# Rescheduling of the last routing tiles, the bias table and the static expert's remainder around the first expert

A Trainium2 kernel in Tile, reviewed for correctness before it was run.

## The reference

~~~python
import math
import jax, jax.numpy as jnp
from jax import lax
import numpy as np
D_MODEL = 1024
BATCH = 1
SEQ = 1024
DEPTH = 1
MIX_WIDTH = D_MODEL
CONV_WIDTH = MIX_WIDTH // 2
FFT_WIDTH = MIX_WIDTH - CONV_WIDTH
GROUP_DIM = 64
CONV_HEADS = CONV_WIDTH // GROUP_DIM
FFT_GROUPS = FFT_WIDTH // GROUP_DIM
IN_PROJ_WIDTH = 3 * CONV_WIDTH + FFT_WIDTH
CONV_K = 3
MEM_LEN = 256
XATTN_HEADS = 4
XATTN_HEAD_DIM = D_MODEL // XATTN_HEADS
N_EXPERTS = 32
TOP_K = 4
D_EXPERT = D_MODEL
SWIGLU_LIMIT = 7.0
SWIGLU_ALPHA = 1.702
ROW_BLOCK = 128
EPS = 1e-5
kernel_name = "hymba_conv_fnet_xmem_moe_encoder"
def rmsnorm(x, g):
    xf = x.astype(jnp.float32)
    y = xf * lax.rsqrt(jnp.mean(xf * xf, axis=-1, keepdims=True) + EPS)
    return (y * g.astype(jnp.float32)).astype(x.dtype)
def short_conv3(u, w):
    up = jnp.pad(u, ((0, 0), (1, 1), (0, 0)))
    return w[0] * up[:, :-2] + w[1] * up[:, 1:-1] + w[2] * up[:, 2:]
def hybrid_mixer(h, w_in, conv_w, g_conv_out, g_fft_out, w_out):
    bsz, s, _ = h.shape
    z = h @ w_in
    b_gate = z[..., :CONV_WIDTH]
    c_gate = z[..., CONV_WIDTH:2 * CONV_WIDTH]
    v = z[..., 2 * CONV_WIDTH:3 * CONV_WIDTH]
    u = z[..., 3 * CONV_WIDTH:]
    y_conv = b_gate * short_conv3(c_gate * v, conv_w)
    uf = u.astype(jnp.float32).reshape(bsz, s, FFT_GROUPS, GROUP_DIM)
    y_fft = jnp.fft.fftn(uf, axes=(1, 3), norm="ortho").real
    y_fft = y_fft.reshape(bsz, s, FFT_WIDTH).astype(h.dtype)
    y = jnp.concatenate([rmsnorm(y_conv, g_conv_out), rmsnorm(y_fft, g_fft_out)], axis=-1)
    return y @ w_out
def memory_cross_attention(h, mem_n, w_q, w_k, w_v, w_o):
    bsz, s, d = h.shape
    m = mem_n.shape[1]
    q = (h @ w_q).reshape(bsz, s, XATTN_HEADS, XATTN_HEAD_DIM)
    k = (mem_n @ w_k).reshape(bsz, m, XATTN_HEADS, XATTN_HEAD_DIM)
    v = (mem_n @ w_v).reshape(bsz, m, XATTN_HEADS, XATTN_HEAD_DIM)
    scores = jnp.einsum('bshd,bmhd->bhsm', q, k).astype(jnp.float32) * (XATTN_HEAD_DIM ** -0.5)
    p = jax.nn.softmax(scores, axis=-1).astype(v.dtype)
    o = jnp.einsum('bhsm,bmhd->bshd', p, v).reshape(bsz, s, d)
    return o @ w_o
def moe_ffn(h, w_router, b_router, w_gate_up, b_gate_up, w_down, b_down):
    bsz, s, d = h.shape
    t = bsz * s
    hf = h.reshape(t, d)
    logits = (hf @ w_router).astype(jnp.float32) + b_router.astype(jnp.float32)
    top_v, top_i = lax.top_k(logits, TOP_K)
    top_w = jax.nn.softmax(top_v, axis=-1)
    n_assign = t * TOP_K
    flat_e = top_i.reshape(n_assign)
    flat_tok = jnp.repeat(jnp.arange(t, dtype=jnp.int32), TOP_K)
    flat_w = top_w.reshape(n_assign)
    order = jnp.argsort(flat_e)
    sorted_e = flat_e[order]
    counts = jnp.bincount(flat_e, length=N_EXPERTS)
    padded = ((counts + ROW_BLOCK - 1) // ROW_BLOCK) * ROW_BLOCK
    start = jnp.cumsum(counts) - counts
    pad_end = jnp.cumsum(padded)
    pad_start = pad_end - padded
    dest = pad_start[sorted_e] + jnp.arange(n_assign) - start[sorted_e]
    n_blocks = -(-n_assign // ROW_BLOCK) + N_EXPERTS
    n_rows = n_blocks * ROW_BLOCK
    row_tok = jnp.full((n_rows,), t, dtype=jnp.int32).at[dest].set(flat_tok[order])
    row_w = jnp.zeros((n_rows,), jnp.float32).at[dest].set(flat_w[order])
    block_e = jnp.minimum(
        jnp.searchsorted(pad_end, jnp.arange(n_blocks) * ROW_BLOCK, side='right'), N_EXPERTS - 1)
    h_pad = jnp.concatenate([hf, jnp.zeros((1, d), hf.dtype)], axis=0)
    xs = h_pad[row_tok].reshape(n_blocks, ROW_BLOCK, d)
    def expert_block(args):
        xb, e = args
        gu = xb @ w_gate_up[e] + b_gate_up[e]
        gate = jnp.minimum(gu[:, :D_EXPERT], SWIGLU_LIMIT)
        up = jnp.clip(gu[:, D_EXPERT:], -SWIGLU_LIMIT, SWIGLU_LIMIT)
        glu = gate * jax.nn.sigmoid(SWIGLU_ALPHA * gate)
        return ((up + 1.0) * glu) @ w_down[e] + b_down[e]
    out = lax.map(expert_block, (xs, block_e)).reshape(n_rows, d)
    y = jnp.zeros((t + 1, d), out.dtype).at[row_tok].add(out * row_w[:, None].astype(out.dtype))
    return y[:t].reshape(bsz, s, d)
def setup_inputs(seed: int = 0) -> dict:
    key = jax.random.key(seed)
    ks = jax.random.split(key, 24)
    f32 = jnp.float32
    def nrm(k, shape, scale):
        return jax.random.normal(k, shape, f32) * scale
    def gain(k, shape):
        return 1.0 + 0.02 * jax.random.normal(k, shape, f32)
    L = DEPTH
    return {
        "x": nrm(ks[0], (BATCH, SEQ, D_MODEL), 1.0),
        "mem": nrm(ks[1], (BATCH, MEM_LEN, D_MODEL), 1.0),
        "norm_mix": gain(ks[2], (L, D_MODEL)),
        "w_in": nrm(ks[3], (L, D_MODEL, IN_PROJ_WIDTH), D_MODEL ** -0.5),
        "conv_w": nrm(ks[4], (L, CONV_K, CONV_WIDTH), CONV_K ** -0.5),
        "g_conv_out": gain(ks[5], (L, CONV_WIDTH)),
        "g_fft_out": gain(ks[6], (L, FFT_WIDTH)),
        "w_out": nrm(ks[7], (L, MIX_WIDTH, D_MODEL), MIX_WIDTH ** -0.5),
        "norm_xattn": gain(ks[8], (L, D_MODEL)),
        "norm_mem": gain(ks[9], (L, D_MODEL)),
        "w_q": nrm(ks[10], (L, D_MODEL, D_MODEL), D_MODEL ** -0.5),
        "w_k": nrm(ks[11], (L, D_MODEL, D_MODEL), D_MODEL ** -0.5),
        "w_v": nrm(ks[12], (L, D_MODEL, D_MODEL), D_MODEL ** -0.5),
        "w_o": nrm(ks[13], (L, D_MODEL, D_MODEL), D_MODEL ** -0.5),
        "norm_ffn": gain(ks[14], (L, D_MODEL)),
        "w_router": nrm(ks[15], (L, D_MODEL, N_EXPERTS), D_MODEL ** -0.5),
        "b_router": nrm(ks[16], (L, N_EXPERTS), 0.01),
        "w_gate_up": nrm(ks[17], (L, N_EXPERTS, D_MODEL, 2 * D_EXPERT), D_MODEL ** -0.5),
        "b_gate_up": nrm(ks[18], (L, N_EXPERTS, 2 * D_EXPERT), 0.02),
        "w_down": nrm(ks[19], (L, N_EXPERTS, D_EXPERT, D_MODEL), D_EXPERT ** -0.5),
        "b_down": nrm(ks[20], (L, N_EXPERTS, D_MODEL), 0.02),
        "norm_final": gain(ks[21], (D_MODEL,)),
    }
def reference(x, mem, norm_mix, w_in, conv_w, g_conv_out, g_fft_out, w_out,
              norm_xattn, norm_mem, w_q, w_k, w_v, w_o, norm_ffn, w_router, b_router,
              w_gate_up, b_gate_up, w_down, b_down, norm_final):
    for l in range(DEPTH):
        h = rmsnorm(x, norm_mix[l])
        x = x + hybrid_mixer(h, w_in[l], conv_w[l], g_conv_out[l], g_fft_out[l], w_out[l])
        h = rmsnorm(x, norm_xattn[l])
        mem_n = rmsnorm(mem, norm_mem[l])
        x = x + memory_cross_attention(h, mem_n, w_q[l], w_k[l], w_v[l], w_o[l])
        h = rmsnorm(x, norm_ffn[l])
        x = x + moe_ffn(h, w_router[l], b_router[l], w_gate_up[l], b_gate_up[l], w_down[l], b_down[l])
    return rmsnorm(x, norm_final)
_drawn_inputs = setup_inputs
def setup_inputs(seed=0):
    import zlib
    import numpy as np
    out = dict(_drawn_inputs(seed))
    spreads = {}
    factors = {'norm_xattn': 6.783,
     'norm_mem': 4.567,
     'b_gate_up': 20.724,
     'b_down': 23.789,
     'norm_final': 7.56,
     'norm_ffn': 5.135,
     'b_router': 6.892}
    for name, (base, spread) in spreads.items():
        noise = np.random.default_rng([zlib.crc32(name.encode()), seed]).standard_normal(out[name].shape)
        drawn = base * np.exp(spread * noise) if base else spread * noise
        out[name] = __import__('jax').numpy.asarray(drawn.astype(out[name].dtype))
    for name, factor in factors.items():
        out[name] = (out[name] * factor).astype(out[name].dtype)
    return out
~~~

## The kernel before

This version passed the check below.

Parts that the change does not touch are left out, as marked.

~~~python
from contextlib import ExitStack
import numpy as np
import concourse.bass as bass
import concourse.tile as tile
from concourse import mybir
from concourse.bass import ds
from concourse._compat import with_exitstack
F32 = mybir.dt.float32
F32R = mybir.dt.float32r
BF16 = mybir.dt.bfloat16
I32 = mybir.dt.int32
U32 = mybir.dt.uint32
AF = mybir.ActivationFunctionType
ALU = mybir.AluOpType
AX = mybir.AxisListType
P = 128
S = 1024
D = 1024
KT = D // P
H2 = 512
HF = 256
NE = 32
ESTR = S + P
EPS = 1e-5
LIMIT = 7.0
RS = -8192.0
ALPHA = 1.702
SIGMOID_LIMIT = float(1.0 / (1.0 + np.exp(-ALPHA * LIMIT)))
N64 = 0
N32 = 17
STATIC = NE - 1
EARLY = 5
NBLK = 64
RAWS = 6
RAWS_WHOLE = 9
SLOTS = 18
BEYOND = 1
WHOLE_FIRST = 8
RAWS_FIRST = 3
WHOLE_LAST = 4
AHEAD_HEAVY = (7, 5, 7, 6, 7, 6, 5, 3, 5, 5, 6, 5, 6, 3, 3, 3, 3, 6, 1, 5, 3, 6, 6, 8)
AHEAD_LIGHT = (3, 8, 4, 5, 8, 5, 4, 1, 2, 5, 4, 5, 1, 2, 2, 2, 3, 1, 4, 1, 3, 4, 2, 2)
AHEAD_FIRST = (1, 5, 4, 4, 3, 3, 2, 3, 2, 4, 3, 5, 3, 3, 2, 4, 3, 4, 5, 5, 4, 4, 3, 4)
ON_DVE = ((8, 0),)
AHEAD_REM = (2, 3, 4, 5)
AHEAD_LOOP = (1, 5, 5, 6, 5, 5, 4, 5, 5, 7, 6, 7, 6, 4, 3, 6, 5, 6, 5, 6, 4, 5, 6, 5)
AHEAD_LAST = (1, 4, 3, 5, 4, 4, 3, 2, 2, 5, 4, 5, 4, 4, 3, 4, 3, 4, 3, 5, 4, 5, 4, 5)
REM = (2, 4, 0, 4, 4, 1)
PLACE_HEAVY = (13, 17, 19, 21)
PLACE_LIGHT = (13, 18, 20, 21)
PLACE_FIRST = (10, 17, 18, 21)
PLACE_LOOP = (13, 17, 21, 23)
PLACE_LAST = (11, 16, 0, 0)
KINDS = ("first", "heavy", "light", "loop", "last")
AHEAD = dict(zip(KINDS, (AHEAD_FIRST, AHEAD_HEAVY, AHEAD_LIGHT, AHEAD_LOOP, AHEAD_LAST)))
PLACE = dict(zip(KINDS, (PLACE_FIRST, PLACE_HEAVY, PLACE_LIGHT, PLACE_LOOP, PLACE_LAST)))
V_GMIX, V_GXA, V_GMEM, V_GFFN, V_GC, V_GF, V_CW = 0, 8, 16, 24, 32, 36, 40
C_ID, C_TRI, C_COS, C_SIN, C_ALT = 0, 128, 256, 384, 512
def rem_rows(r):
    if r < N64 or r == STATIC:
        return 64
    return 32 if r < N32 else 0
def rank_order():
    heavy, light = list(range(N32)), list(range(N32, STATIC))
    n, nl = len(heavy) + len(light), len(light)
    order = [STATIC]
    for i in range(n):
        order.append(light.pop(0) if (i + 1) * nl // n > i * nl // n else heavy.pop(0))
    return order
@with_exitstack
def kernel_body(ctx: ExitStack, tc: tile.TileContext, A, out, dbg=None):
    nc = tc.nc
    PS = bass.MemoryType.PSUM
    cp = ctx.enter_context(tc.tile_pool(name="cp", bufs=1))
    dp = ctx.enter_context(tc.tile_pool(name="dp", bufs=1, space=bass.MemoryType.DRAM))
    mp = ctx.enter_context(tc.tile_pool(name="mp", bufs=1))
    mmp = ctx.enter_context(tc.tile_pool(name="mmp", bufs=4, space=PS))
    tpp = ctx.enter_context(tc.tile_pool(name="tpp", bufs=2, space=PS))
    smp = ctx.enter_context(tc.tile_pool(name="smp", bufs=2, space=PS))
    ordered = ExitStack()
    ordered.enter_context(tc.manual_schedule())
    def mm_bank(name="mm"):
        return mmp.tile([P, H2], F32, name=name, tag="mm")
    def tp_bank(name="tp"):
        return tpp.tile([P, H2], F32, name=name, tag="tp")
    def sm_bank(name="sm"):
        return smp.tile([P, H2], F32, name=name, tag="sm")
    def s8(name, shape, dt=F32):
        return mp.tile(list(shape), dt, name=name, tag="s8", bufs=20)
    def s4(name, shape, dt=F32):
        return mp.tile(list(shape), dt, name=name, tag="s4", bufs=7)
    def t2(name, shape=(P, H2), dt=F32):
        return mp.tile(list(shape), dt, name=name, tag="t2", bufs=6)
    def small(name, shape, dt=F32, bufs=1):
        return mp.tile(list(shape), dt, name=name, bufs=bufs)
# ... lines 96 to 155 left out
    def rms_row(dg, dst):
        ps = sm_bank("rowps")[:, :dg.shape[-1]]
        nc.tensor.matmul(ps, ones, dg, start=True, stop=True)
        nc.scalar.activation(dst, ps, AF.Copy)
    def sq_acc(src, acc, first, eng=nc.vector):
        n = src.shape[-1]
        if first:
            nc.scalar.activation(acc, src, AF.Square)
        else:
# ... lines 165 to 167 left out
    acc_d = dp.tile([S + P, D], F32, name="acc_d")
    h_d = dp.tile([S + P, D], F32, name="h_d")
    x1_d = dp.tile([2, KT, P, H2], F32, name="x1_d")
    tab_d = dp.tile([NE * ESTR, 2], I32, name="tab_d")
    ov_d = dp.tile([NBLK, 2], I32, name="ov_d")
# ... lines 173 to 210 left out
    vec = cp.tile([P, 52], F32, name="vec")
    nc.scalar.dma_start(out=vec, in_=A["vec"])
    cst = cp.tile([P, 2 * P], F32, name="cst")
    ident = cst[:, C_ID:C_ID + P]
    ones = cp.tile([P, P], F32, name="ones")
    nc.vector.memset(ones, 1.0)
    nc.scalar.activation(ones[:, 0:1], ones[:, 0:1], AF.Copy)
    brt = cp.tile([P, NE], F32, name="brt")
    iot = cp.tile([P, NE], F32, name="iot")
    iote = cp.tile([P, NE], F32, name="iote")
    ioti = cp.tile([P, NE], I32, name="ioti")
    fold = cp.tile([P, NE], F32, name="fold")
    tri = cp.tile([P, P], BF16, name="tri")
    oneb = cp.tile([P, P], BF16, name="oneb")
    msum = cp.tile([P, NE], F32, name="msum")
    msb = cp.tile([P, NE], BF16, name="msb")
    tokid = cp.tile([P, 8], I32, name="tokid")
    eid = cp.tile([P, 8], F32, name="eid")
    jd = cp.tile([P, 2], F32, name="jd")
# ... lines 230 to 261 left out
    def u_out(ps, ct, h):
        nc.vector.tensor_tensor(uT[h][:, ct, :], ps, row1[:, h, :], op=ALU.mult)
    load_w(1, pieces=2, between=lambda q: load_x(0, q))
    load_w(2)
    load_x(1, 0)
# ... lines 267 to 308 left out
    AB = []
# ... lines 310 to 339 left out
    def fold_pe(ct):
        if not AB:
            AB.extend([[s8(f"ab{i}{q}", [P, 4, H2], F32R) for q in range(2)] for i in range(2)])
        th, tl = folds[ct][:, :4, :], folds[ct][:, 4:, :]
        for i in range(2):
# ... lines 345 to 351 left out
    def conv(ct, hooks, middle=None):
# ... lines 353 to 383 left out
        hooks[2]()
    def nothing():
        pass
    def fold_first():
# ... lines 388 to 390 left out
    def fold_next(ct):
        def go():
            fold_pe(ct)
            if ct < 3:
                fold_dve(ct + 1)
        return go
    dtab = []
    def dft_tables():
        dtab.extend([s8("dth", [P, 8, HF], F32R), s8("dtl", [P, 8, HF], F32R)])
        for i in range(4):
            raw = t2("dtr")
# ... lines 402 to 425 left out
    def mem_norm():
        mq = mem["q"]
        rms_row(mem["r"], mq[:, 1, :])
        for k in range(KT):
            nc.vector.scalar_tensor_tensor(mem_k(k), mem_k(k), vec[:, V_GMEM + k:V_GMEM + k + 1], mq[:, 1, :],
                                           op0=ALU.mult, op1=ALU.mult)
    conv(2, [nothing, dft_tables, load_mem])
    conv(3, [mem_squares, mem_rms, nothing], mem_norm)
    yfh = [s8(f"yfh{q}", [P, 2, S], F32R) for q in range(2)]
    yfl = [s8(f"yfl{q}", [P, 2, S], F32R) for q in range(2)]
# ... lines 436 to 561 left out
    def logit_scale(sums):
        rs = rms_cols(sums, D, 256.0)
        nrs = small("nrs", [P, 8])
        nc.vector.tensor_scalar(nrs, rs, -1.0, None, op0=ALU.mult)
        sc.extend([rs, nrs])
    pT, late = [], []
    def flush():
# ... lines 569 to 625 left out
    def split_v(t):
        if t == 5:
            vt.extend([s8("vth", [P, KT, HF], F32R), s8("vtl", [P, KT, HF], F32R)])
        if t >= 5 and t < 7:
            s = slice((t - 5) * 4, (t - 4) * 4)
            split(vT[:, s, :], vt[0][:, s, :], vt[1][:, s, :])
    sums = []
    M = scores_matrix(0, (catch_up, lambda: sums.append(sum_cols(row4))))
    logit_scale(sums[0])
    scores(0, M, lambda t: None)
    M = scores_matrix(1)
    scores(1, M, split_v)
    VW = []
# ... lines 639 to 670 left out
    def load_bias():
        bd.extend([s4("bdn", [3 * NE, D], F32R), s4("bdr", [3 * NE, D])])
        for i in range(3):
            nc.scalar.dma_start(out=bd[1][i * NE:(i + 1) * NE], in_=A["b_down"])
# ... lines 675 to 685 left out
    BT = []
    def tile_r(x2):
        ps = lt["ps"] = sm_bank("lgps")
        for k in range(2):
# ... lines 690 to 693 left out
    def tile_a(t, x2, c0):
        T = tiles[t]
# ... lines 696 to 699 left out
        for q in range(2):
            tb = tp_bank()
            for j in range(4):
                nc.tensor.transpose(tb[:, j * P:(j + 1) * P], x2(q * 4 + j)[:, tsl], ident)
            if (t, q) in ON_DVE:
                nc.vector.tensor_copy(T["xt"][:, q * H2:(q + 1) * H2], tb)
            else:
# ... lines 707 to 711 left out
    def tile_b(t):
        T = tiles[t]
# ... lines 714 to 725 left out
    def tile_o(t):
        T = tiles[t]
        w = T["w"]
        oh = T["oh"] = mp.tile([P, 4, NE], F32, name="oh", tag="oh", bufs=3)
# ... lines 730 to 737 left out
        ow = mp.tile([P, 4, NE], F32, name="ow", tag="oh", bufs=3)
        nc.vector.tensor_tensor(ow, oh, w[:, 24:28, None].to_broadcast([P, 4, NE]), op=ALU.mult)
        w3 = T["w3"] = mp.tile([P, 4, NE], F32R, name="w3", tag="oh", bufs=3)
# ... lines 741 to 744 left out
    def tile_n(t):
        T = tiles[t]
        T["ht"] = s4("ht", [P, D])
        nc.vector.scalar_tensor_tensor(T["ht"], T["xt"], T["r3"][:, 1:2], gff, op0=ALU.mult, op1=ALU.mult)
    def tile_s(t):
        nc.scalar.dma_start(out=h_d[(t + 1) * P:(t + 2) * P, :], in_=tiles[t]["ht"])
    def tile_c(t):
        T = tiles[t]
# ... lines 753 to 755 left out
    def tile_w(t):
        T = tiles[t]
# ... lines 758 to 761 left out
    def tile_d(t):
        T = tiles[t]
# ... lines 764 to 783 left out
    def tile_e(t):
        T = tiles[t]
# ... lines 786 to 794 left out
    nload, nsplit = [0], [0]
    steps = []
    dead, pairs, slots = [0], [0], [SLOTS]
    def prologue(i):
# ... lines 799 to 871 left out
    def transpose_split(src, dst, q, one=False):
# ... lines 873 to 875 left out
        tv = tb.rearrange("p (a b) -> p a b", a=4)
        if one and (one, q) in ON_DVE:
            nc.vector.tensor_copy(f(dst[:, 0, q * 4:q * 4 + 4, :]), tv)
        elif one:
# ... lines 880 to 882 left out
    def x_main(i, q):
        s = st[i]
        if q == 0:
            s["xt"] = s8("xthl", [P, 2, KT, P], F32R)
        transpose_split(lambda j: s["xg"][:, (q * 4 + j) * P:(q * 4 + j + 1) * P], s["xt"], q, whole(12 * i) and 8 + i)
    def x_rem(i):
        s = st[i]
        m = s["m"]
# ... lines 891 to 901 left out
    def main_mm(i, j, middle=None):
# ... lines 903 to 914 left out
        if wh is None:
            for k in range(4):
                nc.tensor.matmul(ps, f(l[:, 0, g * 4 + k, :]), raw[:, k, :], start=j >= 8 and g == 0 and k == 0, stop=g == 1 and k == 3)
                if k % 2 and steps:
                    steps.pop(0)()
                if k == 1 and middle:
                    middle()
            return
        for k in range(4):
# ... lines 924 to 926 left out
            nc.tensor.matmul(ps, l[:, 1, kk, :], wh[:, k, :], start=False, stop=g == 1 and k == 3)
            if k % 2 and steps:
                steps.pop(0)()
            if k == 1 and middle:
                middle()
# ... lines 932 to 953 left out
    def h_main(i, c):
        s = st[i]
        if c == 0:
            s["ht"] = s8("hthl", [P, 2, KT, P], F32R)
        transpose_split(lambda j: s[f"h{c}"][:, j * P:(j + 1) * P], s["ht"], c, whole(12 * i + 8))
    def take_rem(i, c):
        r = st[i][f"re{c}"] = t2("re")
        nc.scalar.activation(r, st[i][f"r{c}"], AF.Copy)
    def h_rem(i, c):
        s = st[i]
        m = s["m"]
        if c == 0:
            s["hr"] = s4("hrt", [P, KT, m])
        tb = tp_bank()
        for j in range(4):
            nc.tensor.transpose(tb[:, j * P:(j + 1) * P], s[f"re{c}"][:, j * P:(j + 1) * P], ident)
        tv = s[f"re{c}"][:, :8 * m].rearrange("p (j t n) -> p j t n", j=4, t=2)
        tw = tb.rearrange("p (j u t n) -> p j u t n", j=4, u=64 // m, t=2)
        nc.vector.tensor_tensor(tv, tw[:, :, 0], s["bT"][:, c, :, :, None].to_broadcast([P, 4, 2, m]), op=ALU.add)
        if m == 32:
            nc.vector.tensor_tensor(tv, tv, tw[:, :, 1], op=ALU.add)
        ab = t2("ga").rearrange("p (a j n) -> p a j n", a=2, j=4)
        a, b = ab[:, 0, :, :m], ab[:, 1, :, :m]
        swiglu(s["hr"][:, c * 4:c * 4 + 4, :], tv[:, :, 0], tv[:, :, 1], a, b)
    def y_main(i):
        s = st[i]
        y = s4("y", [P, D])
        for c in range(2):
            nc.scalar.activation(y[:, hs[c]], s[f"d{c}"], AF.Copy, scale=f(s["idx"][:, 1:2]))
        scatter_add(acc_d[:, :], s["idx"][:, 0:1], y)
    def y_rem(i):
        s = st[i]
        m, rd = s["m"], s["rd"]
        n = 2 * m
        yr, w = t2("yr"), f(s["idr"][:n, 1:2])
        if m == 32:
            nc.scalar.activation(yr[:n], rd[n:], AF.Copy)
            nc.vector.tensor_tensor(yr[:n], rd[:n], yr[:n], op=ALU.add)
            nc.scalar.activation(yr[:n], yr[:n], AF.Copy, scale=w)
        else:
            nc.scalar.activation(yr, rd, AF.Copy, scale=w)
        scatter_add(acc_d.rearrange("r (b w) -> (r b) w", w=H2), s["ids"][:n], yr[:n])
    def expert(i, hook=None, last=False):
        s = st[i]
        m, postponed = s["m"], s["r"] == STATIC
        n = i + 1 if i + 1 < NE else None
        kind = "first" if i == 0 else "last" if i == NE - 1 else "loop" if i == NE - 2 else "heavy" if m else "light"
        h0, h1, x0, x1 = PLACE[kind]
        ahead = AHEAD[kind]
        todo = {p: [] for p in range(24)}
        todo[7].append(lambda: glu_main(i, 0))
        todo[15].append(lambda: glu_main(i, 1))
        def rem_postponed():
            x_rem(i)
            for p in (1, 3, 5, 7):
                rem_mm(i, p)
                if p % 4 == 3:
                    take_rem(i, p // 4)
                load_more(eng=nc.gpsimd)
                split_to(12 * i + 7 + AHEAD_REM[p // 2])
            h_rem(i, 0)
        todo[h0].append(lambda: h_main(i, 0))
        todo[h1].append(lambda: h_main(i, 1))
        if n:
            todo[x0].append(lambda: x_main(n, 0))
            todo[x1].append(lambda: x_main(n, 1))
        if postponed:
            todo[15].append(rem_postponed)
            todo[19] += [lambda: rem_mm(i, 9), lambda: h_rem(i, 1)]
            todo[23] += [lambda: rem_mm(i, 11), lambda: y_rem(i)]
        def place(p):
            for t in todo[p] + agenda.pop(24 * i + p, []):
                t()
            if p == 23 and not last:
                y_main(i)
            load_more(eng=nc.gpsimd if i == 0 else nc.sync)
            split_to(12 * i + p // 2 + ahead[p])
        for j in range(12):
            load_more(eng=nc.gpsimd if i == 0 else nc.sync)
            if hook and j in hook:
                hook[j]()
            q = 12 * i + j
            main_mm(i, (0, 1, 2, 3, 4, 5, 6, 7, 8, 10, 9, 11)[j] if last else j, lambda: place(2 * j))
            if whole(q):
                used_raw(q)
            else:
                pairs[0] -= 1
            place(2 * j + 1)
    def plan(i):
        lead, lx, lt, l0, l1, ly = REM
        at = lambda p, fn, *arg: agenda.setdefault(p, []).append(lambda: fn(*arg))
        p = 24 * i - 2 * lead + 1
        at(p + 2 - lx, x_rem, i)
        for j in range(1, 12, 2):
            at(p + 2 * j, rem_mm, i, j)
        for c, l in ((0, l0), (1, l1)):
            at(p + 8 * c + 6 + lt, take_rem, i, c)
            at(p + 8 * c + 6 + l, h_rem, i, c)
        at(p + 22 + ly, y_rem, i)
    agenda = {}
    for i in range(1, NE):
        if rem_rows(order[i]):
            plan(i)
    def early():
        ps = sm_bank("exps")
        nc.tensor.matmul(ps[:, 0:1], oneb, msb[:, 0:1], start=True, stop=True)
        e = small("ex", [P, 1])
        nc.vector.tensor_scalar(e, ps[:, 0:1], -1.0, float(P), op0=ALU.mult, op1=ALU.add)
        nc.vector.tensor_scalar(e, e, 0.0, None, op0=ALU.max)
        nc.vector.tensor_tensor(iote[:, 0:1], iote[:, 0:1], e, op=ALU.add)
        ex.append(e)
    def bias_load():
        BT.extend([s4("BT", [P, D], F32R), s8("braw", [P, D])])
        for i in range(4):
            nc.scalar.dma_start(out=BT[1][i * 32:(i + 1) * 32], in_=A["b_gate_up"][:, (i // 2) * D:(i // 2 + 1) * D])
    def bias_table():
        nc.vector.tensor_scalar(BT[1][64:], BT[1][64:], 1.0, None, op0=ALU.add)
        for t in range(2):
            o = slice(64 - 64 * t, 128 - 64 * t)
            nc.vector.tensor_scalar(ohr[o, t, :], iot[o], 0.0, None, op0=ALU.mult)
            nc.vector.tensor_copy(ohr[t * 64:t * 64 + 64, t, STATIC:STATIC + 1], eid[t * 64:t * 64 + 64, 4:5])
        nc.scalar.activation(BT[0], BT[1], AF.Copy)
        for i in (32, 96):
            nc.vector.tensor_tensor(BT[0][i:i + 32], BT[1][i:i + 32], f(BT[0][i:i + 32]), op=ALU.subtract)
    def x2_chunk(c0, hooks):
        h, cn = c0 // H2, HF
        x2t = s8("x2T", [P, KT, HF])
        x2 = lambda k: x2t[:, k, :]
        csl = slice(c0 - h * H2, c0 - h * H2 + cn)
        for ft in range(KT):
            xr = t2("xres2")
            nc.sync.dma_start(out=xr[:, :cn], in_=x1_d[h, ft, :, csl])
            ps = mm_bank()
            fsl = slice((ft % 4) * P, (ft % 4 + 1) * P)
            V = VW[ft // 4]
            mm3(ps[:, :cn], [((V[j // 4][0][:, j % 4, fsl], V[j // 4][1][:, j % 4, fsl]),
                              (pT[j // 4][h][0][:, j % 4, csl], pT[j // 4][h][1][:, j % 4, csl])) for j in range(KT)])
            nc.vector.tensor_tensor(x2(ft), ps[:, :cn], xr[:, :cn], op=ALU.add)
            if ft in hooks:
                hooks[ft]()
        return x2
    def places(*todo):
        return {k: (lambda fs=fs: [fn(*arg) for fn, *arg in fs]) for k, fs in enumerate(todo)}
    def two_tiles(t, x2, c0):
        a = [[] for _ in range(8)]
        a[0].append((tile_r, x2))
        for k, u in ((0, t), (3, t + 1)):
            a[k] += [(tile_a, u, x2, c0), (tile_b, u)]
            a[k + 1] += [(tile_o, u)]
            a[k + 2] += [(tile_n, u)]
            a[k + 3][:0] = [(tile_c, u), (tile_w, u), (tile_d, u)]
            a[k + 4] += [(tile_s, u), (tile_e, u)]
        return a
    xA = x2_chunk(0, places([(load_router,)], [(load_bias,)], [(row_table,)], [(padding,)], [(prepare,)], [(prepare_bias,)]))
    xB = x2_chunk(HF, places(*two_tiles(0, xA, 0)))
    C = two_tiles(2, xB, HF)
    C[5].append((bias_load,))
    ohr = small("ohr", [P, 2, NE], F32R)
    xC = x2_chunk(H2, places(*C))
    prologue(0)
    first = lambda: load_more(RAWS_FIRST)
    xD = x2_chunk(H2 + HF, places(
        [(tile_r, xC), (tile_a, 4, xC, H2), (tile_b, 4)],
        [(tile_o, 4), (bias_table,)],
        [(tile_c, 4), (tile_w, 4), (tile_d, 4)],
        [(tile_a, 5, xC, H2), (tile_n, 4), (early,), (first,), (tile_s, 4), (tile_b, 5)],
        [(tile_o, 5)],
        [(split_to, 1), (tile_e, 4), (tables, 0)],
        [(tile_c, 5), (tile_n, 5), (tile_w, 5), (tile_d, 5)],
        [(tile_s, 5), (tile_e, 5)]))
    dump("h", h_d)
    dump("acc", acc_d)
    ordr = small("ordr", [1, NE + 1], I32)
    x_main(0, 0)
    tile_r(xD)
    x_main(0, 1)
    tile_a(6, xD, H2 + HF)
    tile_a(7, xD, H2 + HF)
    load_more(eng=nc.gpsimd)
    tile_b(6)
    tile_o(6)
    tile_n(6)
    def count_order():
        rk = s4("rk", [P, D])
        cnt, key, gt, R = rk[:, 0:4], rk[:, 32:64], rk[:, 64:96], rk[:, 96:128]
        ov, iob, sel, ge, bs = (rk[:NE, a:a + n] for a, n in ((128, 8), (192, 64), (256, 64), (320, 64), (384, 2)))
        lst = rk[0:1, 448:576].bitcast(I32).rearrange("o (b c) -> o b c", c=2)
        msb4 = rk[:, 576:640].bitcast(BF16).rearrange("p (a e) -> p a e", a=4)
        nc.vector.tensor_copy(msb4, msum[:, None, :].to_broadcast([P, 4, NE]))
        nc.gpsimd.iota(iob, pattern=[[1, NBLK]], base=0, channel_multiplier=0, allow_small_or_imprecise_dtypes=True)
        def counts():
            ps = sm_bank("cntps")
            nc.tensor.matmul(ps[:, 0:1], msb4.rearrange("p a e -> p (a e)"), oneb[:, 0:1], start=True, stop=True)
            nc.tensor.matmul(ps[:, 32:64], oneb, msb, start=True, stop=True)
            nc.vector.tensor_copy(cnt[:, 0:1], ps[:, 0:1])
            nc.vector.scalar_tensor_tensor(key, ps[:, 32:64], 32.0, iot, op0=ALU.mult, op1=ALU.subtract)
            nc.vector.memset(key[:, 0:1], -64.0)
            nc.vector.scalar_tensor_tensor(cnt[:, 1:2], cnt[:, 0:1], 32.0, eid[:, 0:1], op0=ALU.mult, op1=ALU.subtract)
            nc.vector.scalar_tensor_tensor(cnt[:, 1:2], cnt[:, 1:2], eid[:, 1:2], eid[:, 2:3], op0=ALU.mult, op1=ALU.add)
            nc.vector.tensor_scalar(gt, key, cnt[:, 1:2], 0.0, op0=ALU.is_gt, op1=ALU.add, accum_out=cnt[:, 2:3])
            nc.vector.tensor_scalar(R, iot, cnt[:, 2:3], None, op0=ALU.is_equal)
            nc.vector.scalar_tensor_tensor(ov[:, 0:1], ex[0][:32], eid[:32, 4:5], cnt[:32, 0:1], op0=ALU.mult, op1=ALU.add)
            nc.vector.tensor_copy(ov[:, 1:2], eid[:32, 0:1])
        def ranks():
            ps = sm_bank("ordps")
            nc.tensor.matmul(ps[:1, 0:NE], eid[:32, 0:1], R[:32], start=True, stop=True)
            nc.vector.tensor_copy(ordr[:, 0:NE], ps[:1, 0:NE])
            for t in range(2):
                nc.vector.tensor_copy(ohr[t * 64:t * 64 + 64, t, :], R[t * 64:t * 64 + 64])
            ready[0] = True
        ps3 = {}
        def surplus():
            ps3[0] = sm_bank("ovps")
            nc.tensor.matmul(ps3[0][:32, 0:2], R[:32], ov[:, 0:2], start=True, stop=True)
            nc.vector.tensor_copy(ov[:, 2:4], ps3[0][:32, 0:2])
            nc.vector.tensor_tensor(ov[:, 4:5], ov[:, 2:3], eid[:32, 3:4], op=ALU.subtract)
            nc.vector.tensor_scalar(sel, iob, float(P), None, op0=ALU.mult)
            nc.vector.tensor_scalar(ge[:, :16], sel[:, :16], ov[:, 4:5], 0.0, op0=ALU.is_lt, op1=ALU.add, accum_out=ov[:, 5:6])
        def firsts():
            nc.tensor.matmul(ps3[0][:32, 8:9], cst[:32, C_TRI:C_TRI + 32], ov[:, 5:6], start=True, stop=True)
            nc.vector.tensor_copy(ov[:, 6:7], ps3[0][:32, 8:9])
            nc.vector.tensor_tensor(ov[:, 7:8], ov[:, 6:7], ov[:, 5:6], op=ALU.add)
            nc.vector.tensor_scalar(ge, iob, ov[:, 6:7], None, op0=ALU.is_ge)
            nc.vector.scalar_tensor_tensor(sel, iob, ov[:, 7:8], ge, op0=ALU.is_lt, op1=ALU.mult)
            nc.vector.scalar_tensor_tensor(bs[:, 0:1], ov[:, 3:4], float(ESTR), eid[:32, 3:4], op0=ALU.mult, op1=ALU.add)
            nc.vector.scalar_tensor_tensor(bs[:, 1:2], ov[:, 6:7], float(-P), bs[:, 0:1], op0=ALU.mult, op1=ALU.add)
        def blocks():
            ps4 = sm_bank("ovps2")
            nc.tensor.matmul(ps4[:1, 0:NBLK], ov[:, 3:4], sel, start=True, stop=True)
            nc.tensor.matmul(ps4[:1, NBLK:2 * NBLK], bs[:, 1:2], sel, start=True, stop=True)
            nc.tensor.matmul(ps4[:1, 2 * NBLK:2 * NBLK + 1], ov[:, 5:6], ones[:32, 0:1], start=True, stop=True)
            nc.vector.tensor_copy(lst[:, :, 0], ps4[:1, 0:NBLK])
            nc.vector.scalar_tensor_tensor(lst[:, :, 1], iob[0:1, :], float(P), ps4[:1, NBLK:2 * NBLK], op0=ALU.mult, op1=ALU.add)
            nc.vector.tensor_copy(ordr[:, NE:NE + 1], ps4[:1, 2 * NBLK:2 * NBLK + 1])
            nc.scalar.dma_start(out=ov_d.rearrange("(o b) c -> o b c", o=1), in_=lst)
            dump("ordr", ordr)
            dump("tab", tab_d)
            dump("lst", ov_d)
        steps.extend([counts, ranks, surplus, firsts, blocks])
    def h0():
        tile_c(6)
        tile_w(6)
        tile_d(6)
        tile_s(6)
    def h1():
        tile_b(7)
        tile_o(7)
        tile_n(7)
        tile_e(6)
    def h2():
        tile_c(7)
        tile_d(7)
    def h3():
        tile_w(7)
        tile_s(7)
        count_order()
    def h4():
        tile_e(7)
        rem_tables(0)
    expert(0, {1: h0, 2: h1, 3: h2, 4: h3, 5: h4})
    expert(1)
    nblk = nc.values_load(ordr[0:1, NE:NE + 1], min_val=0, max_val=NBLK)
    def beyond():
        ordered.close()
        with tc.For_i(0, nblk, 1) as it:
            row = small("row", [1, 2], I32)
            nc.sync.dma_start(out=row, in_=ov_d[ds(it, 1), :])
            e = nc.sync.value_load(row[0:1, 0:1], min_val=0, max_val=NE - 1)
            base = nc.sync.value_load(row[0:1, 1:2], min_val=0, max_val=NE * ESTR - P)
            idx = small("idx", [P, 2], I32, bufs=3)
            nc.sync.dma_start(out=idx, in_=tab_d[ds(base, P), :])
            x = s4("oxg", [P, D])
            gather(x, h_d, idx, P)
            xt, ht = s4("oxt", [P, KT, P]), s4("oht", [P, KT, P])
            tb, pa, pb = tp_bank(), mm_bank(), mm_bank()
            for q in range(2):
                for j in range(4):
                    nc.tensor.transpose(tb[:, j * P:(j + 1) * P], x[:, (q * 4 + j) * P:(q * 4 + j + 1) * P], ident)
                nc.scalar.activation(xt[:, q * 4:q * 4 + 4, :], tb.rearrange("p (a b) -> p a b", a=4), AF.Copy)
            src = A["w_exp"][ds(e, 1)].rearrange("o j p f -> (o j) p f")
            oraw = [s8("oraw", [P, 4, H2]) for _ in range(2)]
            brow = s4("brow", [1, H2])
            hh, tmp = t2("hh"), (t2("g"), t2("sg"), t2("u"))
            def prod(ps, lhs, js, bias):
                if bias is not None:
                    nc.sync.dma_start(out=brow, in_=A["b_gate_up"][ds(e, 1), bias:bias + H2])
                    nc.tensor.matmul(ps, ones[0:1, :], brow, start=True, stop=False)
                for g in range(2):
                    raw = oraw[g]
                    nc.sync.dma_start(out=raw, in_=src[js[g]].rearrange("p (k f) -> p k f", k=4))
                    for k in range(4):
                        nc.tensor.matmul(ps, lhs[:, g * 4 + k, :], raw[:, k, :], start=bias is None and g == 0 and k == 0,
                                         stop=g == 1 and k == 3)
                return ps
            for c in range(2):
                pg = prod(pa, xt, (4 * c, 4 * c + 2), c * H2)
                pu = prod(pb, xt, (4 * c + 1, 4 * c + 3), D + c * H2)
                glu(hh, pg, pu, H2, P, tmp)
                for j in range(4):
                    nc.tensor.transpose(tb[:, j * P:(j + 1) * P], hh[:, j * P:(j + 1) * P], ident)
                nc.scalar.activation(ht[:, c * 4:c * 4 + 4, :], tb.rearrange("p (a b) -> p a b", a=4), AF.Copy)
            yo = x
            for c in range(2):
                pd = prod((pa, pb)[c], ht, (8 + c, 10 + c), None)
                nc.scalar.activation(yo[:, hs[c]], pd, AF.Copy, scale=f(idx[:, 1:2]))
            scatter_add(acc_d[:, :], idx[:, 0:1], yo)
        ordered.enter_context(tc.manual_schedule())
        slots[0] = SLOTS
    for i in range(2, NE - 1):
        if i == NE - 2:
            slots[0] = SLOTS - 2
        expert(i, {BEYOND: beyond} if i == NE - 2 else None)
    z = NE - 1
    fa, fr = [], []
    fin = {}
    def scale_cols(r, n):
        nc.vector.tensor_scalar(r[:, 0, :n], r[:, 0, :n], 1.0 / D, EPS, op0=ALU.mult, op1=ALU.add)
        rsqrt(r[:, 1, :n], r[:, 0, :n], r[:, 2, :n])
    def final_load():
        gfin = fin["g"] = s4("gfin", [P, D])
        nc.scalar.dma_start(out=gfin, in_=A["norm_final"].partition_broadcast(P))
        nc.scalar.activation(gfin, gfin, AF.Copy, scale=1.0 / RS)
        base = fin["base"] = s4("base", [P, D])
        gather(base, acc_d, st[z]["idx"], P)
        for q in range(4):
            fa.append(s8("fa", [P, 2, D]))
            nc.sync.dma_start(out=fa[q], in_=acc_d[(2 * q + 1) * P:(2 * q + 3) * P, :].rearrange("(a p) d -> p a d", a=2))
    def final_squares(q):
        def go():
            if q % 2 == 0:
                fr.append(small("fr", [P, 3, 4], bufs=2))
            for a in range(2):
                t = (q % 2) * 2 + a
                nc.scalar.activation(t2("fq", [P, D], BF16), fa[q][:, a, :], AF.Square, accum_out=fr[q // 2][:, 0, t:t + 1])
        return go
    def final_cols(u):
        return lambda: scale_cols(fr[u], 4)
    def final_store(q, pool=False):
        def go():
            for a in range(2):
                t = (q % 2) * 2 + a
                row, r = fa[q][:, a, :], fr[q // 2][:, 1, t:t + 1]
                if pool:
                    nc.scalar.activation(row, row, AF.Copy, scale=r)
                    nc.gpsimd.tensor_tensor(row, row, fin["g"], op=ALU.mult)
                else:
                    nc.vector.scalar_tensor_tensor(row, row, r, fin["g"], op0=ALU.mult, op1=ALU.mult)
            nc.sync.dma_start(out=out[(2 * q + 1) * P:(2 * q + 3) * P, :].rearrange("(a p) d -> p a d", a=2), in_=fa[q])
        return go
    def last_add(c):
        s, base = st[z], fin["base"]
        if c == 0:
            fin["r"] = small("fr", [P, 3, 4], bufs=2)
        r = fin["r"]
        nc.vector.scalar_tensor_tensor(base[:, hs[c]], s[f"d{c}"], f(s["idx"][:, 1:2]), base[:, hs[c]], op0=ALU.mult, op1=ALU.add)
        nc.scalar.activation(t2("fq", [P, D], BF16)[:, :H2], base[:, hs[c]], AF.Square, accum_out=r[:, 0, 2 + c:3 + c])
    def both(*fs):
        def go():
            for g in fs:
                g()
        return go
    sq, cols, store = final_squares, final_cols, final_store
    expert(z, {1: both(final_load), 6: both(sq(0)), 7: both(sq(1)), 8: both(sq(2), cols(0)), 9: both(sq(3), store(0), store(1, True)), 10: both(lambda: last_add(0), cols(1), store(2)), 11: both(store(3))}, last=True)
    last_add(1)
    base, r = fin["base"], fin["r"]
    nc.vector.tensor_tensor(r[:, 0, 0:1], r[:, 0, 2:3], r[:, 0, 3:4], op=ALU.add)
    scale_cols(r, 1)
    nc.vector.scalar_tensor_tensor(base, base, r[:, 1, 0:1], fin["g"], op0=ALU.mult, op1=ALU.mult)
    nc.gpsimd.indirect_dma_start(out=out[:, :], out_offset=bass.IndirectOffsetOnAxis(ap=st[z]["idx"][:, 0:1], axis=0),
                                 in_=base, in_offset=None)
    ordered.close()
def _tables():
    n = np.arange(256)
    tabs = []
    for fn in (np.cos, np.sin):
        for e in range(2):
            t = fn(2.0 * np.pi * ((n[:, None] * (2 * n[None, :] + e)) % S) / S).astype(np.float32)
            tabs.append(t.reshape(2, P, 256).transpose(1, 0, 2).reshape(P, H2))
    dft = np.concatenate(tabs, axis=1)
    c = np.arange(P)
    same = (c[:, None] // 64) == (c[None, :] // 64)
    a64 = 2.0 * np.pi * (((c[:, None] % 64) * (c[None, :] % 64)) % 64) / 64
    cst = np.zeros((P, 768), np.float32)
    cst[:, C_ID:C_ID + P] = np.eye(P)
    cst[:, C_TRI:C_TRI + P] = c[:, None] < c[None, :]
    cst[:, C_COS:C_COS + P] = np.where(same, np.cos(a64), 0.0) / 256.0
    cst[:, C_SIN:C_SIN + P] = np.where(same, np.sin(a64), 0.0) / 256.0
    cst[:, C_ALT:C_ALT + 256] = np.where(n % 2, -1.0, 1.0)[None, :]
    eid = np.zeros((P, 8), np.float32)
    e = c % NE
    eid[:, 0] = e
    eid[:, 1] = e != 0
    eid[:, 2] = np.where(e == 0, -64.0, 0.0)
    eid[:, 3] = [P + rem_rows(r) for r in e]
    eid[:, 4] = e == 0
    jd = np.stack([c // 32, c // 64], 1).astype(np.float32)
    return dict(dft=dft, cst=cst, eid=eid, jd=jd)
def _cols(w, n):
    return w.reshape(w.shape[0] // P, P, w.shape[1] // n, n).transpose(2, 1, 0, 3)
def _heads(w):
    return w.reshape(4, 2, P, 2, H2).transpose(0, 3, 2, 1, 4)
def layout(inputs):
    a = {k: np.asarray(v) for k, v in inputs.items()}
    def col(v):
        return v.reshape(-1, P).T
    cw = a["conv_w"][0]
    o = dict(_tables())
    o["xT"] = a["x"][0].T.reshape(KT, P, 2, H2).transpose(2, 0, 1, 3)
    o["memT"] = a["mem"][0].T.reshape(KT, P, HF).transpose(1, 0, 2)
    o["vec"] = np.concatenate([col(a["norm_mix"][0]), col(a["norm_xattn"][0]), col(a["norm_mem"][0]), col(a["norm_ffn"][0]),
                               col(a["g_conv_out"][0]), col(a["g_fft_out"][0])] + [col(cw[j]) for j in range(3)], axis=1)
    for n in ("w_in", "w_out", "w_k", "w_v"):
# ... lines 1366 to 1379 left out
def kernel(**inputs):
# ... lines 1381 to 1384 left out
    for name, a in layout(inputs).items():
        arrays[f"in_{name}"] = a
        args[name] = nc.dram_tensor(f"in_{name}", a.shape, mybir.dt.from_np(a.dtype), kind="ExternalInput").ap()
    res = nc.dram_tensor("out_dram", (S + P, D), F32, kind="ExternalOutput").ap()
# ... lines 1389 to 1393 left out
~~~

## The change

The change smooths the passage from routing into the expert phase. The work of token tiles 6 and 7, formerly grouped in hooks `h0` to `h4`, is cut into small entries in `steps`, which `main_mm` runs between the matmuls of expert 0, so that the tensor engine is not held up by bursts. The bias load moves one hook earlier in the third x2 chunk, the bias table moves into that chunk, and the per-tile stages in the fourth chunk are spread more evenly. The static expert's remainder transposes move two places earlier, and the one copy sent to VectorE goes back to ScalarE.

~~~diff
--- before.py
+++ after.py
@@ -40,9 +40,9 @@
 WHOLE_LAST = 4
 AHEAD_HEAVY = (7, 5, 7, 6, 7, 6, 5, 3, 5, 5, 6, 5, 6, 3, 3, 3, 3, 6, 1, 5, 3, 6, 6, 8)
 AHEAD_LIGHT = (3, 8, 4, 5, 8, 5, 4, 1, 2, 5, 4, 5, 1, 2, 2, 2, 3, 1, 4, 1, 3, 4, 2, 2)
 AHEAD_FIRST = (1, 5, 4, 4, 3, 3, 2, 3, 2, 4, 3, 5, 3, 3, 2, 4, 3, 4, 5, 5, 4, 4, 3, 4)
-ON_DVE = ((8, 0),)
+ON_DVE = ()
 AHEAD_REM = (2, 3, 4, 5)
 AHEAD_LOOP = (1, 5, 5, 6, 5, 5, 4, 5, 5, 7, 6, 7, 6, 4, 3, 6, 5, 6, 5, 6, 4, 5, 6, 5)
 AHEAD_LAST = (1, 4, 3, 5, 4, 4, 3, 2, 2, 5, 4, 5, 4, 4, 3, 4, 3, 4, 3, 5, 4, 5, 4, 5)
 REM = (2, 4, 0, 4, 4, 1)
@@ -1003,9 +1003,8 @@
         todo = {p: [] for p in range(24)}
         todo[7].append(lambda: glu_main(i, 0))
         todo[15].append(lambda: glu_main(i, 1))
         def rem_postponed():
-            x_rem(i)
             for p in (1, 3, 5, 7):
                 rem_mm(i, p)
                 if p % 4 == 3:
                     take_rem(i, p // 4)
@@ -1017,8 +1016,9 @@
         if n:
             todo[x0].append(lambda: x_main(n, 0))
             todo[x1].append(lambda: x_main(n, 1))
         if postponed:
+            todo[13].append(lambda: x_rem(i))
             todo[15].append(rem_postponed)
             todo[19] += [lambda: rem_mm(i, 9), lambda: h_rem(i, 1)]
             todo[23] += [lambda: rem_mm(i, 11), lambda: y_rem(i)]
         def place(p):
@@ -1106,30 +1106,30 @@
         return a
     xA = x2_chunk(0, places([(load_router,)], [(load_bias,)], [(row_table,)], [(padding,)], [(prepare,)], [(prepare_bias,)]))
     xB = x2_chunk(HF, places(*two_tiles(0, xA, 0)))
     C = two_tiles(2, xB, HF)
-    C[5].append((bias_load,))
+    C[4].append((bias_load,))
+    C[7].append((bias_table,))
     ohr = small("ohr", [P, 2, NE], F32R)
     xC = x2_chunk(H2, places(*C))
     prologue(0)
     first = lambda: load_more(RAWS_FIRST)
     xD = x2_chunk(H2 + HF, places(
         [(tile_r, xC), (tile_a, 4, xC, H2), (tile_b, 4)],
-        [(tile_o, 4), (bias_table,)],
-        [(tile_c, 4), (tile_w, 4), (tile_d, 4)],
-        [(tile_a, 5, xC, H2), (tile_n, 4), (early,), (first,), (tile_s, 4), (tile_b, 5)],
-        [(tile_o, 5)],
+        [(tile_o, 4)],
+        [(tile_c, 4), (tile_d, 4), (tile_n, 4), (tile_s, 4)],
+        [(tile_a, 5, xC, H2), (tile_w, 4), (first,), (tile_b, 5)],
+        [(early,), (tile_o, 5)],
         [(split_to, 1), (tile_e, 4), (tables, 0)],
-        [(tile_c, 5), (tile_n, 5), (tile_w, 5), (tile_d, 5)],
-        [(tile_s, 5), (tile_e, 5)]))
+        [(tile_c, 5), (tile_n, 5), (tile_d, 5)],
+        [(tile_w, 5), (tile_s, 5), (tile_e, 5)]))
     dump("h", h_d)
     dump("acc", acc_d)
     ordr = small("ordr", [1, NE + 1], I32)
+    tile_r(xD)
+    tile_a(6, xD, H2 + HF)
     x_main(0, 0)
-    tile_r(xD)
     x_main(0, 1)
-    tile_a(6, xD, H2 + HF)
-    tile_a(7, xD, H2 + HF)
     load_more(eng=nc.gpsimd)
     tile_b(6)
     tile_o(6)
     tile_n(6)
@@ -1189,29 +1189,24 @@
             dump("ordr", ordr)
             dump("tab", tab_d)
             dump("lst", ov_d)
         steps.extend([counts, ranks, surplus, firsts, blocks])
-    def h0():
-        tile_c(6)
-        tile_w(6)
-        tile_d(6)
-        tile_s(6)
-    def h1():
-        tile_b(7)
-        tile_o(7)
-        tile_n(7)
-        tile_e(6)
-    def h2():
-        tile_c(7)
-        tile_d(7)
-    def h3():
-        tile_w(7)
-        tile_s(7)
-        count_order()
-    def h4():
+    def both(*fs):
+        def go():
+            for g in fs:
+                g()
+        return go
+    def on(fn, *arg):
+        return lambda: fn(*arg)
+    steps.extend([
+        on(tile_a, 7, xD, H2 + HF), on(tile_b, 7), nothing,
+        on(tile_c, 6), both(on(tile_d, 6), on(tile_w, 6)), both(on(tile_o, 7), on(tile_s, 6)),
+        both(on(tile_n, 7), on(tile_e, 6)), nothing,
+        on(tile_c, 7), both(on(tile_d, 7), on(tile_w, 7), count_order), on(tile_s, 7)])
+    def static_rest():
         tile_e(7)
         rem_tables(0)
-    expert(0, {1: h0, 2: h1, 3: h2, 4: h3, 5: h4})
+    expert(0, {5: static_rest})
     expert(1)
     nblk = nc.values_load(ordr[0:1, NE:NE + 1], min_val=0, max_val=NBLK)
     def beyond():
         ordered.close()
@@ -1306,13 +1301,8 @@
             fin["r"] = small("fr", [P, 3, 4], bufs=2)
         r = fin["r"]
         nc.vector.scalar_tensor_tensor(base[:, hs[c]], s[f"d{c}"], f(s["idx"][:, 1:2]), base[:, hs[c]], op0=ALU.mult, op1=ALU.add)
         nc.scalar.activation(t2("fq", [P, D], BF16)[:, :H2], base[:, hs[c]], AF.Square, accum_out=r[:, 0, 2 + c:3 + c])
-    def both(*fs):
-        def go():
-            for g in fs:
-                g()
-        return go
     sq, cols, store = final_squares, final_cols, final_store
     expert(z, {1: both(final_load), 6: both(sq(0)), 7: both(sq(1)), 8: both(sq(2), cols(0)), 9: both(sq(3), store(0), store(1, True)), 10: both(lambda: last_add(0), cols(1), store(2)), 11: both(store(3))}, last=True)
     last_add(1)
     base, r = fin["base"], fin["r"]
~~~

## The check

The check is the build for the chip, then a run in the instruction-level simulator with its race detector on. The run must end, and the outputs must be finite and agree with the reference within bounds. The ways it can end:

A. it passes
B. a data race: two accesses to the same memory (SBUF, PSUM or DRAM) that nothing orders, a PSUM bank conflict among them
C. a semaphore race: a wait that different increments can meet, or an increment or clear that is not ordered with a wait and can change what the wait sees
D. deadlock or hang: instructions wait on each other for ever, whether the build finds the cycle, the simulator stops, or the run times out
E. NaN or inf turns up in an output or on the way
F. wrong values: finite, but they differ from the reference by more than the check allows
G. a read of memory that was never written or still holds another tile's data, or an access out of bounds
H. the build refuses the kernel: no space, an operand or instruction that the hardware rules do not allow, or a check of the builder such as low-precision accumulation
I. the chip stops the program with an error

## The review, before the run

**Names and closures.** `both` now stands before its first use and still serves the final phase. `nothing` exists. `ohr` is created before `xC = x2_chunk(...)` runs `bias_table`. An empty `ON_DVE` simply takes the other branches. All safe.

**Bias table.** `bias_load` at `C[4]` follows `tile_a` of tile 3 in `C[3]`, the last reader of `xB`, so an s8 slot is free for `braw`. `BT[0]` takes its s4 slot at `C[7]`, where fewer s4 tiles live than at its old place. Safe.

**Early cut.** `early` must see tiles 0 to 4 only and must change `iote` before tile 5 gets destinations. It now follows `tile_d(4)` (hook 2) and precedes `tile_o(5)` (hook 4) and `tile_c(5)`/`tile_d(5)` (hook 6). `tile_b(5)` now runs before it, which is harmless if `tile_b` only ranks logits. Probably safe.

**Tag "oh", 3 buffers.** Each `tile_o` takes all three. `tile_d(4)`/`tile_w(4)` precede `tile_o(5)`, tile 5's precede `tile_o(6)`, and step 4 (`tile_d(6)`, `tile_w(6)`) precedes step 5 (`tile_o(7)`). Safe.

**`tile_d` before `tile_w`.** The old code already did this for tile 7. Safe.

**`tile_b(7)` before `tile_c(6)`.** This is new: `T["w"]` of tiles 6 and 7 may now live together. With one buffer and a read in `tile_d(6)` it would deadlock at build. The allocation is hidden; this is a small risk.

**s4, 7 slots.** A plausible peak at `tile_e(6)` is `gff`, `bdn`, `BT`, `xt6`, `xt7`, `ht7` and one staging tile: 7, as before. `rk` now arrives before `tile_s(7)`, but `gff` and `xt6` are gone by then. Probably safe.

**PSUM.** Steps inside an accumulation group were already allowed and use other banks. At most two main accumulators of `mm` are open at j=3.

**`ready`.** `ranks` moves from j=4 to j=6, k=1. The largest `split_to` argument before that is 5+5=10, below 12. `x_main(1, 0)` waits until place 18. Safe.

**Step count against the hook.** `main_mm` pops at k=1 and k=3, two steps per call. Before the hook at j=5, calls j=0 to 4 have popped ten entries, indices 0 to 9. Index 9 is `both(on(tile_d, 7...), on(tile_w, 7), count_order)`. Index 10, `on(tile_s, 7)`, runs only inside `main_mm(0, 5)`.

The hook `static_rest` runs before that call: `tile_e(7)`, then `rem_tables(0)`. In the old code `h3` issued `tile_s(7)` and `h4` then called `rem_tables(0)`. The order is now reversed.

`rem_tables` is hidden, but `tables(0)` must gather `xg`, because `x_main(0, 0)` transposes it with no other suitable call in between. By the same pattern `rem_tables(0)` loads `idr` and gathers the remainder rows from `h_d`. The old `rem_postponed` went from `x_rem` straight into `rem_mm`, which also suggests that `x_rem` only transposes.

The gather is therefore issued before the store to `h_d[8*P:9*P]`. Tile orders a read after earlier writes only. The later store becomes a write after read, so there is no race, but the gather finds rows that nothing has written.

Are such rows named? `early` sends tokens of tiles 5 to 7 that chose expert 0 to rows from 128 on. About 16 per tile gives some 48, within `rem_rows(STATIC)` = 64. Roughly 16 of them belong to tile 7, and `tile_d(7)` has just entered them in the table. The simulator holds NaN in that DRAM. It passes through `x_rem`, `rem_mm` and `y_rem` into `acc_d` and the output.

Moving `x_rem` to place 13 is sound in itself: place 13 follows the hook. It does not repair the gather's position.

**Least trust:** `on(tile_s, 7)` as the eleventh step against `expert(0, {5: static_rest})`. The remaining doubt is whether the remainder gather really sits in `rem_tables`, and whether the report names the NaN or the unwritten read.

A 17%, B 3%, C 1%, D 7%, E 52%, F 4%, G 13%, H 2%, I 1%

Forecast: E.

## The result

The version produced NaN or inf.

~~~text
NonfiniteError: h_d_75 has 18432 nan elements, 28.125% of the runs that the gather moves
~~~

## The repair

A later version passed the same check. Against the failing version:

~~~diff
--- before.py
+++ after.py
@@ -1194,20 +1194,20 @@
         def go():
             for g in fs:
                 g()
         return go
     def on(fn, *arg):
         return lambda: fn(*arg)
     steps.extend([
         on(tile_a, 7, xD, H2 + HF), on(tile_b, 7), nothing,
         on(tile_c, 6), both(on(tile_d, 6), on(tile_w, 6)), both(on(tile_o, 7), on(tile_s, 6)),
-        both(on(tile_n, 7), on(tile_e, 6)), nothing,
-        on(tile_c, 7), both(on(tile_d, 7), on(tile_w, 7), count_order), on(tile_s, 7)])
+        both(on(tile_n, 7), on(tile_e, 6)), on(tile_s, 7),
+        on(tile_c, 7), both(on(tile_d, 7), on(tile_w, 7), count_order)])
     def static_rest():
         tile_e(7)
         rem_tables(0)
     expert(0, {5: static_rest})
     expert(1)
     nblk = nc.values_load(ordr[0:1, NE:NE + 1], min_val=0, max_val=NBLK)
     def beyond():
         ordered.close()
         with tc.For_i(0, nblk, 1) as it:
~~~

## Why

**The order in the failing version.** The change puts eleven entries into `steps` and keeps one hook, `expert(0, {5: static_rest})`. In `expert`, the hook for `j` runs before `main_mm(i, j, ...)`. `main_mm` pops a step at `if k % 2 and steps`, so at k=1 and k=3, two per call.

Calls j=0 to 4 of expert 0 therefore pop ten entries, indices 0 to 9. Index 9 is `both(on(tile_d, 7), on(tile_w, 7), count_order)`. Index 10, `on(tile_s, 7)`, can first be popped inside the call for j=5. The hook for j=5 comes before that call and runs `tile_e(7)` and `rem_tables(0)`.

`tile_s(7)` is the store `out=h_d[(t + 1) * P:(t + 2) * P, :]`, which fills rows 8·128 to 9·128 of `h_d`. Any gather from `h_d` that `rem_tables(0)` issues thus stands before the store of tile 7. Tile orders a read after writes that precede it in code, so the store becomes a later write and nothing makes the gather wait.

In the version that passed, `h3` (hook 4) issued `tile_s(7)` and `h4` (hook 5) then called `rem_tables(0)`. The change reversed that pair.

**The message.** 18432 elements at 28.125% means the gather moves 65536 elements, which is 64 rows of 1024. `rem_rows(STATIC)` is 64, so this is the size of the static expert's remainder. A main gather of 128 full rows would give 14.06% instead. 18432 elements are 18 rows, close to the 16 that one tile of 128 tokens would send to one of 32 experts at four choices each.

The stores of tiles 5 and 6 come earlier: `tile_s(5)` in the fourth chunk, and `tile_s(6)` as index 5, popped in the call for j=2. That leaves tile 7 as the source of the missing rows.

**The repair.** `on(tile_s, 7)` replaces the `nothing` at index 7, and the eleventh entry goes away. Index 6 holds `tile_n(7)`, which makes `ht`, so the store still follows its producer. Index 7 is popped at k=3 in the call for j=3, ahead of the hook at j=5. All ten entries are now issued before `static_rest`, and the gather is a read after an earlier write that Tile orders.

This cures the fault, since the rows hold tile 7's data when they are read. It does not silence the check. `tile_c(7)` and the entry at index 9 keep their places and have no part in the cure. A side effect is that the steps which `count_order` adds begin one pop earlier. The repair leaves the moved `x_rem`, the bias table, `early` and `ON_DVE` as the failing version had them, so none of these is the cause.

**What stays open.** The body of `rem_tables` is left out, so the gather's place there is inferred. The inference is strong: a gather in `x_rem` at place 13, after the call for j=6, would follow the store even in the failing version. Whether the gather moves 64 full rows or 128 half rows is not settled, as both give 65536 elements. The row ids are not printed, so that all 18 belong to tile 7 rests on the code order.

## On a chip

The gather would be issued ahead of the store on a chip too, so the static expert's remainder would take whatever `h_d` happened to hold for those rows, and their contributions would be wrong unless those bytes happened to be right, with no wait in the code shown to prevent it. The NaN itself comes from the simulator's fill of unwritten memory. This rests on the order in the code; no chip run is shown.

## The review in hindsight

The forecast and the cause were both right. The step that decided it was the count "calls j=0 to 4 have popped ten entries, indices 0 to 9", set against the hook that runs before the call for j=5. The review then compared the old order of `h3` and `h4` and saw that the pair was reversed.

It also placed the gather in `rem_tables` by the pattern of `tables(0)`, with support from the old `rem_postponed`, which suggested that `x_rem` only transposes. The result agrees with that place for the gather. Its estimate of roughly 16 rows from tile 7 stands against 18 found.

One detail went further than the run: it followed the NaN through `x_rem`, `rem_mm` and `y_rem` to the output, while the simulator already objected at the gather from `h_d`.

## What to carry to other kernels

When work moves from fixed hooks into a queue that is drained at a fixed rate, count the pops before each remaining hook and check that every producer the hook relies on is among them. Automatic dependency tracking orders a read only after writes issued before it, so a store that slips behind its reader becomes a legal later write and shows up as no race. Dividing the checker's element count by the row length gives the number of missing rows, and dividing the same count by the reported share gives the size of the gather, which can help identify it.
